# A change to a kernel

A Trainium2 kernel in raw Bass. Each change is traced through the code before it is run; then its result is given, and at the end why.

## The inputs

From the reference program:

~~~python
D_MODEL = 1024
BATCH = 1
SEQ = 1024
DEPTH = 1
HEAD_DIM = 64
ROPE_THETA = 10000.0
NORM_EPS = 1e-6
NEG_INF = -1e30
BIG = 1e4
NSA_HEADS = 8
NSA_KV_HEADS = 2
NSA_GROUP = NSA_HEADS // NSA_KV_HEADS
CMP_BLOCK = 32
CMP_STRIDE = 16
CMP_HIDDEN = 256
SLC_BLOCK = 64
SLC_TOPN = 8
SLC_LOCAL = 2
WINDOW = 512
NSA_QCHUNK = 64
DSA_HEADS = 8
IDX_HEADS = 4
IDX_DIM = 64
DSA_TOPK_MAX = 256
DSA_QCHUNK = 128
D_FF = -(-8 * D_MODEL // (3 * 256)) * 256
IN_SPLIT = (
    NSA_HEADS * HEAD_DIM,
    NSA_KV_HEADS * HEAD_DIM,
    NSA_KV_HEADS * HEAD_DIM,
    NSA_KV_HEADS * HEAD_DIM,
    NSA_KV_HEADS * HEAD_DIM,
    NSA_KV_HEADS * HEAD_DIM,
    NSA_KV_HEADS * HEAD_DIM,
    3 * NSA_HEADS,
    DSA_HEADS * HEAD_DIM,
    HEAD_DIM,
    HEAD_DIM,
    IDX_HEADS * IDX_DIM,
    IDX_DIM,
    IDX_HEADS,
    2 * D_MODEL,
)
D_IN = sum(IN_SPLIT)
kernel_name = 'hybrid_nsa_dsa_gated_block'
_drawn_inputs = setup_inputs
def setup_inputs(seed: int = 0) -> dict:
    key = jax.random.key(seed)
    ks = jax.random.split(key, 17)
    f32 = jnp.float32
    def w(k, shape, fan_in):
        return jax.random.normal(k, shape, f32) * fan_in ** -0.5
    def gain(k, shape):
        return 1.0 + 0.05 * jax.random.normal(k, shape, f32)
    return {
        'x': jax.random.normal(ks[0], (BATCH, SEQ, D_MODEL), f32),
        'norm_mix': gain(ks[1], (DEPTH, D_MODEL)),
        'w_in': w(ks[2], (DEPTH, D_MODEL, D_IN), D_MODEL),
        'cmp_pos_k': 0.1 * jax.random.normal(ks[3], (DEPTH, CMP_BLOCK, HEAD_DIM), f32),
        'cmp_w1_k': w(ks[4], (DEPTH, CMP_BLOCK * HEAD_DIM, CMP_HIDDEN), CMP_BLOCK * HEAD_DIM),
        'cmp_w2_k': w(ks[5], (DEPTH, CMP_HIDDEN, HEAD_DIM), CMP_HIDDEN),
        'cmp_pos_v': 0.1 * jax.random.normal(ks[6], (DEPTH, CMP_BLOCK, HEAD_DIM), f32),
        'cmp_w1_v': w(ks[7], (DEPTH, CMP_BLOCK * HEAD_DIM, CMP_HIDDEN), CMP_BLOCK * HEAD_DIM),
        'cmp_w2_v': w(ks[8], (DEPTH, CMP_HIDDEN, HEAD_DIM), CMP_HIDDEN),
        'w_branch_nsa': w(ks[9], (DEPTH, NSA_HEADS * HEAD_DIM, D_MODEL), NSA_HEADS * HEAD_DIM),
        'w_branch_dsa': w(ks[10], (DEPTH, DSA_HEADS * HEAD_DIM, D_MODEL), DSA_HEADS * HEAD_DIM),
        'w_out': w(ks[11], (DEPTH, D_MODEL, D_MODEL), D_MODEL),
        'norm_ffn': gain(ks[12], (DEPTH, D_MODEL)),
        'w_gate': w(ks[13], (DEPTH, D_MODEL, D_FF), D_MODEL),
        'w_up': w(ks[14], (DEPTH, D_MODEL, D_FF), D_MODEL),
        'w_down': w(ks[15], (DEPTH, D_FF, D_MODEL), D_FF),
        'norm_final': gain(ks[16], (D_MODEL,)),
    }
def setup_inputs(seed=0):
    import zlib
    import numpy as np
    out = dict(_drawn_inputs(seed))
    spreads = {}
    factors = {'norm_mix': 3.323, 'cmp_pos_k': 8.0, 'cmp_pos_v': 3.856, 'norm_ffn': 3.703}
    for name, (base, spread) in spreads.items():
        noise = np.random.default_rng([zlib.crc32(name.encode()), seed]).standard_normal(out[name].shape)
        drawn = base * np.exp(spread * noise) if base else spread * noise
        out[name] = __import__('jax').numpy.asarray(drawn.astype(out[name].dtype))
    for name, factor in factors.items():
        out[name] = (out[name] * factor).astype(out[name].dtype)
    return out
~~~

## The kernel

This version passes the check below. Parts that the changes do not touch are left out, as marked.

~~~python
from contextlib import ExitStack
import concourse.bass as bass
import numpy as np
from concourse import mybir
F32 = mybir.dt.float32
F32R = mybir.dt.float32r
BF16 = mybir.dt.bfloat16
I32 = mybir.dt.int32
ALU = mybir.AluOpType
ACT = mybir.ActivationFunctionType
X = mybir.AxisListType.X
P = 128
HD = 64
NEG = -1e30
# ... lines 15 to 18 left out
def hybrid_block(nc, A, out, scratch):
    _, S, D = A["x"].shape
    FF = A["w_gate"].shape[2]
    NT, KT, FT = S // P, D // P, FF // P
    HALF, HT = S // 2, S // 2 // P
    H, KV, G = 8, 2, 4
    IH = 4
    TOPK = 256
    WIN = 512
    SLC, NSLC, TOPN = 64, S // 64, 8
    CSTR, CBLK = 16, 32
    NW = (S - CBLK) // CSTR + 1
    JP = CBLK // 2
    HH = A["cmp_w1_k"].shape[2] // P
    off = np.cumsum([0, 512, 128, 128, 128, 128, 128, 128, 24, 512, 64, 64, 256, 64, 4]).tolist()
    (_, o_kc, _, _, _, o_kwn, _, _, o_qb, o_kb, _, _, _, _, o_gm) = off
    IDX, QB, CMP, WKV, QA = "idx", "qb", "cmp", "win", "qa"
    ORDER = [IDX, QB, CMP, WKV, QA]
    COLS = {IDX: (o_kb, o_gm - o_kb), QB: (o_qb, 512), CMP: (o_kc, 512), WKV: (o_kwn, 280), QA: (0, 512)}
# ... lines 38 to 40 left out
    GROUPS = {IDX: [4, 4], QB: [4, 4], CMP: [4, 2], WKV: [4], QA: [4, 4]}
# ... lines 42 to 45 left out
    def sem(name):
        return ctx.enter_context(nc.semaphore(name))
    def sb(stack, name, shape, dt=F32):
        return stack.enter_context(nc.sbuf_tensor(name, shape, dt))
    base, mix = ExitStack(), ExitStack()
# ... lines 51 to 67 stand in the diff
    bit_try = sb(mix, "bit_try", [P, 8], I32)
# ... lines 69 to 75 stand in the diff
    xTh = sb(one, "xTh", [P, KT, S], F32R)
# ... lines 77 to 85 stand in the diff
    ro = [sb(one, f"roped{n}", [P, 512]) for n in range(2)]
    blk = [sb(one, f"blocks{n}", [P, 8, P], F32R) for n in range(2)]
    kcvc = [sb(one, f"kcvc{n}", [P, 2 * P]) for n in range(2)]
    cosT = sb(one, "cosT", [P, NT, HD])
    sinT = sb(one, "sinT", [P, NT, HD])
# ... lines 91 to 95 left out
    with ExitStack() as s:
        iqT = sb(s, "iqT", [P, IH, S], F32R)
        ikT = sb(s, "ikT", [P, 2, S], F32R)
    with ExitStack() as s:
        tq = [sb(s, f"turned{n}", [P, 8, P], F32R) for n in range(2)]
        gst = [sb(s, f"gate_out{n}", [P, 512]) for n in range(2)]
        tk_gt = sb(s, "above", [P, S])
# ... lines 103 to 131 stand in the diff
    c_p = sb(work, "c_p", [P, H, 64])
    c_pT = sb(work, "c_pT", [P, 4, P])
    c_st = sb(work, "c_st", [P, 4, H])
    pg = sb(work, "p_group", [P, KV, 68])
    bs = sb(work, "blk_score", [P, KV, NSLC])
# ... lines 137 to 145 left out
    psum_r = sb(work, "psum_r", [P, 3, NT, H])
    work.close()
    att.close()
    mix.close()
    late = ExitStack()
# ... lines 151 to 168 stand in the diff
        sg = [sb(s, f"silu{n}", [P, HALF]) for n in range(2)]
        af = [sb(s, f"act{n}", [P, HALF]) for n in range(2)]
    hn = [sb(late, f"hn{n}", [P, D]) for n in range(2)]
    gain2 = sb(late, "gain2", [P, D])
    late.close()
    base.close()
    psA = ctx.enter_context(nc.psum_tensor("psA", [P, 4, 512], F32))
    psT = ctx.enter_context(nc.psum_tensor("psT", [P, 4, 512], F32))
    psA2, psT2 = (ps[:].rearrange("p (a b) c -> p a (b c)", a=2) for ps in (psA, psT))
# ... lines 178 to 181 left out
    items1 = sum((chunk_items(w_in, *COLS[c]) for c in ORDER), [])
# ... lines 183 to 190 left out
    items2 = [[(w[:, :, P * j:P * (j + 1)], 512 * n, KT // 2, P) for n, w in enumerate((wa, wb))]
# ... lines 192 to 198 left out
    Z_STEPS, G_STEPS = 8 * len(ORDER), 4 * KT
# ... lines 200 to 205 left out
    class Ring:
# ... lines 207 to 220 left out
        def load(self, sp, n):
            if n >= RAW:
                sp.wait_ge(self.lo_done, n - RAW + 1)
            for src, at, k, w in self.items[n]:
                dst = self.raw[n % RAW][:, at:at + k * w].rearrange("p (k w) -> p k w", k=k)
                sp.dma_start(dst, src).then_inc(self.raw_in[n % RAW], 16)
        def split_hi(self, act, n):
            act.wait_ge(self.raw_in[n % RAW], self.landed[n])
            if n >= RING:
                act.wait_ge(*self.gone[n - RING])
            u = self.used(n)
            nc.scalar.copy(self.hi[n % RING][:, 0:u], self.raw[n % RAW][:, 0:u]).then_inc(self.hi_done, 1)
        def split_lo(self, pool, n):
            pool.wait_ge(self.hi_done, n + 1)
            u = self.used(n)
            nc.gpsimd.tensor_tensor(self.lo[n % RING][:, 0:u], self.raw[n % RAW][:, 0:u],
                                    self.hi[n % RING][:, 0:u].bitcast(F32), ALU.subtract).then_inc(self.lo_done, 1)
# ... lines 238 to 240 left out
    w1 = Ring("w1", items1, free1, raw1, hi1, lo1)
    w2 = Ring("w2", items2, free2, raw2, hi2, lo2)
    zsteps = [(c, i) for c in ORDER for i in range(NT)]
    turned = nth([(q, g) for q, (c, i) in enumerate(zsteps) for g in range(len(GROUPS[c]))])
    spills = nth([q for q, (c, i) in enumerate(zsteps) if c != IDX])
    cmps = nth([q for q, (c, i) in enumerate(zsteps) if c == CMP])
# ... lines 247 to 257 stand in the diff
        return i + 1 - n, n
    def seg(n):
        return [(c, min(c + 512, n * P)) for c in range(0, n * P, 512)]
    E_LAG, T_LAG, V_LAG, F_LAG, Y_LAG = 1, 2, 3, 4, 6
    STEPS6 = len(units) + Y_LAG + 2
    C_BIAS, C_MAX, C_EXP, C_SUM, C_RECIP, C_TURN, C_RANK, C_OUT = 1, 2, 4, 5, 6, 8, 8, 9
    def at(u):
# ... lines 265 to 271 stand in the diff
        a, i, h = at(u - Y_LAG)
        return (a, i) if a in ("slc", "dsa") and h == H - 1 else None
    groups6, opened = [], []
    for u in range(STEPS6):
        a, i, h = at(u - T_LAG)
        if a:
            groups6 += [("p", u - T_LAG, g) for g in range(len(seg(keys_of(a, i)[1])))]
# ... lines 279 to 284 stand in the diff
        if y_of(u):
            groups6.append(("y", *y_of(u)))
# ... lines 287 to 293 stand in the diff
    ysteps = nth([k for k in groups6 if k[0] == "y"])
    groups_y = list(ysteps)
    consts = sem("consts")
    x_in = [sem(f"x_in{n}") for n in range(XR)]
    table_in = sem("table_in")
    sq_done, var_done, sd_done, xs_done = sem("sq"), sem("var"), sem("sd"), sem("xs")
    xt_ps, xh_done, xl_done = sem("xt_ps"), sem("xh"), sem("xl")
    z_ps, z_out, rope_done = sem("z_ps"), sem("z_out"), sem("rope")
    bh_done, bl_done = sem("blk_hi"), sem("blk_lo")
    zt_ps, zt_out = sem("zt_ps"), sem("zt_out")
    spilled = [sem(f"spilled{n}") for n in range(2)]
    id_ps, relu_done, sc_done = sem("id_ps"), sem("relu"), sem("score_sum")
    g_ps, g_out = sem("g_ps"), sem("g_out")
    g_stored = [sem(f"g_stored{n}") for n in range(2)]
# ... lines 308 to 315 stand in the diff
    t_ps, t_act, t_dve = sem("t_ps"), sem("t_act"), sem("t_dve")
    cm_done, cs_out, cr_done, ce_done, cp_done, sb_done = sem("cmp_max"), sem("cs_out"), sem("cmp_recip"), sem("ce"), sem("cp"), sem("slc_bias_done")
    pv_ps, o_out, y_done, yh_done = sem("pv_ps"), sem("o_out"), sem("y_added"), sem("yh")
    gl_in = [sem(f"gl_in{n}") for n in range(2)]
    m_ps, m_done, mh_done, ml_done = sem("m_ps"), sem("m_done"), sem("mh"), sem("ml")
    xl_in = [sem(f"xl_in{n}") for n in range(2)]
    o_ps, h_done = sem("o_ps"), sem("h_done")
    gain_in = sem("gain_in")
    hq_done, hv_done, hd_done, hn_done = sem("hq"), sem("hv"), sem("hd"), sem("hn_done")
    ht_ps, hh_done, hl_done = sem("ht_ps"), sem("hh"), sem("hl")
    f_ps, sg_done, af_done, ah_done, al_done = sem("f_ps"), sem("sg"), sem("af"), sem("ah"), sem("al")
    d_ps, d_done, out_ready, stored = sem("d_ps"), sem("d_done"), sem("out_ready"), sem("stored")
    qD = {"nsa": scratch["q_nsa"], "dsa": scratch["q_dsa"]}
    kD = {"slc": scratch["k_slc"], "win": scratch["k_win"]}
    gD = scratch["gates"]
    for n in range(len(items1)):
        if n < NCH:
            ch, a = n // 4, n % 4
# ... lines 334 to 336 left out
    w2.gone = [(m_ps, 2 * j + 2) for j in range(KT)]
# ... lines 338 to 341 left out
    for t in range(2):
        for f in range(FT):
            w2.gone += [(f_ps, FT * t + f + 1)] * 2
        for n in range(2):
            w2.gone += [(w2.freed, frees + a + 1) for a in range(FT // 2 - 1)] + [(d_ps, 8 * t + 4 * n + 4)]
            frees += FT // 2 - 1
    block = ctx.enter_context(nc.Block())
    def tok(i):
        return slice(P * i, P * (i + 1))
# ... lines 351 to 357 stand in the diff
            for u in range(2):
                for j in range(2):
                    last = eng.tensor_tensor(
                        xc[n][HD * u:HD * (u + 1), 8 * j:8 * j + 8, g, 0:NW], src[:, u::2, j:j + NW],
                        posc[n][HD * g:HD * (g + 1), CSTR * j + u:CSTR * (j + 1):2].unsqueeze(2).to_broadcast([HD, 8, NW]),
                        ALU.add)
                    last.then_inc(done, 1)
    def evac_p(eng, copy, v, act_side):
        a, i, h = at(v)
        for g, (c0, c1) in enumerate(seg(keys_of(a, i)[1])):
            key = ("p", v, g)
            if by_act(key) != act_side:
                continue
            eng.wait_ge(t_ps, g6[key] + 1)
            if v >= 2:
                eng.wait_ge(pv_ps, v - 1)
            copy(pT[v % 2][:, c0 // P:c1 // P, :].rearrange("p k t -> p (k t)"), psT[:, g6[key] % 2, 0:c1 - c0])\
                .then_inc(t_act if act_side else t_dve, 1)
    @block.sync
    def _(sp):
# ... lines 378 to 392 left out
        def spill(q):
# ... lines 394 to 396 left out
            sp.wait_ge(zt_out, turned[q, 0] if c in (CMP, WKV) else turned[q, 1])
# ... lines 398 to 401 left out
            else:
                dst, src = kD["slc" if c == CMP else "win"][:, :, tok(i)], t[:, 0:4, :]
            sp.dma_start(dst, src.bitcast(F32)).then_inc(spilled[n % 2], 16)
        for q in range(Z_STEPS + 3):
            if q < Z_STEPS:
                for n in w1.due(q, RAW + RING):
# ... lines 408 to 447 stand in the diff
            for n in w2.due(m - 2, RAW + RING):
                w2.load(sp, n)
            if m >= 2:
                sp.wait_ge(m_done, m - 1)
# ... lines 452 to 486 left out
    def _(pool):
        total = [0]
        def made(ins):
            ins.then_inc(consts, 1)
            total[0] += 1
            pool.wait_ge(consts, total[0])
# ... lines 493 to 499 left out
        made(pool.memset(winb[:], 0.0))
        select(winb[:, WIN:WIN + P], ALU.is_ge, NEG, 0, 1, [[-1, P]])
        select(winb[:, 0:P], ALU.is_gt, NEG, 0, -1, [[1, P]])
        made(pool.memset(cmpb[:], 0.0))
# ... lines 504 to 515 stand in the diff
        select(free_blk[:], ALU.is_ge, 0.0, -2 * SLC, 1, [[P, NT], [-SLC, NSLC]])
        made(pool.memset(free_blk[:, :, 0:1], 0.0))
        made(pool.memset(set_blk[:], BIG))
        select(set_blk[:], ALU.is_ge, NEG, 0, 1, [[P, NT], [-SLC, NSLC]])
# ... lines 520 to 524 left out
        def then(ins):
            ins.then_inc(pool_seq, 1)
            seq[0] += 1
            pool.wait_ge(pool_seq, seq[0])
        def block_scores(i):
# ... lines 530 to 534 left out
            for k in (2, 3, 4):
                then(nc.gpsimd.tensor_tensor(bs[:], bs[:], pg[:, :, k:k + 64:4], ALU.add))
            then(nc.gpsimd.tensor_tensor(bs[:], bs[:], free_blk[:, i, :].unsqueeze(1).to_broadcast([P, KV, NSLC]), ALU.mult))
            nc.gpsimd.tensor_tensor(bs[:], bs[:], set_blk[:, i, :].unsqueeze(1).to_broadcast([P, KV, NSLC]), ALU.add)\
                .then_inc(bs_done, 1)
# ... lines 540 to 546 stand in the diff
            then(last)
            for a in range(KV):
                last = nc.gpsimd.tensor_tensor(slcb[:, a, w - P:w], slcb[:, a, w - P:w], causal[:, S - P:S], ALU.add)
            last.then_inc(sb_done, 1)
        for u in range(STEPS6):
# ... lines 552 to 564 left out
            i = cmp_tile(u, C_RANK)
            if i is not None and i >= TOPN // 2:
                block_bias(i)
            a, i, h = at(u - F_LAG)
# ... lines 569 to 578 stand in the diff
        a_ = nc.scalar
        for b in range(2):
            for i in range(HT * b, HT * (b + 1)):
                act.wait_ge(x_in[i % XR], 16 * (i // XR + 1))
# ... lines 583 to 587 left out
            a_.activation(stat[:, 2, HT * b:HT * b + HT], stat[:, 1, HT * b:HT * b + HT], ACT.Sqrt).then_inc(sd_done, 1)
# ... lines 589 to 595 left out
        def z_evac(q):
            c, i = zsteps[q]
            ps = psA[:, q % 4, :]
# ... lines 599 to 601 left out
            if c == IDX:
                a_.copy(zs[q % 2][:, 0:448], ps[:, 0:448])
                a_.copy(v_b[:, i, :], ps[:, 64:128])
                last = a_.activation(iw[:, i, :], ps[:, 448:452], ACT.Copy, scale=IH ** -0.5)
            elif c == CMP:
# ... lines 607 to 610 left out
                last = a_.copy(kcvc[q % 2][:, P:2 * P], ps[:, P:2 * P])
            elif c == WKV:
                a_.copy(zs[q % 2][:, 0:128], ps[:, 0:128])
                a_.copy(v_win[:, i, :], ps[:, 128:256])
                last = a_.activation(nsa_gate[:, i, :], ps[:, 256:280], ACT.Sigmoid)
            else:
                last = a_.copy(zs[q % 2][:], ps)
# ... lines 618 to 632 left out
        def turned_out(q):
            c, i = zsteps[q]
            for g, n in enumerate(GROUPS[c]):
                k = turned[q, g]
                ps = psT[:, (NA + k - 1) % 4, :].rearrange("p (b t) -> p b t", b=4)
# ... lines 638 to 641 left out
                if c == IDX and g == 0:
                    a_.copy(kbT[:, :, tok(i)], ps[:, 0:2, :])
                    last = a_.copy(iqT[:, 0:2, tok(i)], ps[:, 2:4, :])
                elif c == IDX:
                    a_.copy(iqT[:, 2:4, tok(i)], ps[:, 0:2, :])
                    last = a_.copy(ikT[:, :, tok(i)], ps[:, 2:4, :])
                elif c == CMP and g == 1:
                    last = a_.copy(kcvcT[:, :, tok(i)], ps[:, 0:2, :])
                else:
# ... lines 651 to 653 left out
                    last = a_.copy(tq[s_ % 2][:, 4 * g:4 * g + 4, :], ps)
# ... lines 655 to 666 left out
        for v, (i, h) in enumerate(iunits):
            act.wait_ge(id_ps, v + 1)
            ps = psA2[:, v % 2, 0:P * (i + 1)]
            a_.activation(ps, ps, ACT.Relu, scale=HD ** -0.5).then_inc(relu_done, 1)
        act.wait_ge(id_ps, len(iunits))
        stage2(NT, Z_STEPS)
        for g in range(G_STEPS):
            for n in w1.due(Z_STEPS + g, RING):
                w1.split_hi(act, n)
            act.wait_ge(g_ps, g + 1)
# ... lines 677 to 695 stand in the diff
                if i >= 1:
                    act.wait_ge(t_ps, g6["co", i - 1, 0] + 1)
                a_.copy(c_pT[:].rearrange("p a t -> p (a t)"), psT[:, g6["cp", i, 0] % 2, :]).then_inc(t_act, 1)
            if y_of(u - 1):
                key = ("y", *y_of(u - 1))
                act.wait_ge(t_ps, g6[key] + 1)
                a_.copy(yTh["dsa" if key[1] == "dsa" else "nsa"][:, :, tok(key[2])],
                        psT[:, g6[key] % 2, :].rearrange("p (k t) -> p k t", k=4)).then_inc(yh_done, 1)
            v = u - E_LAG
            a, i, h = at(v)
            if a:
                n = P * keys_of(a, i)[1]
                act.wait_ge(s_done, v + 1)
                if v >= PR:
                    b, j, _ = at(v - PR)
                    act.wait_ge(t_ps, g6["p", v - PR, len(seg(keys_of(b, j)[1])) - 1] + 1)
# ... lines 712 to 715 left out
            if at(v)[0]:
                evac_p(act, a_.copy, v, True)
            i = cmp_tile(u, C_EXP)
            if i is not None:
                act.wait_ge(cs_out, i + 1)
# ... lines 721 to 727 stand in the diff
                w2.split_hi(act, n)
            act.wait_ge(m_done, m + 1)
            j, half = m // 2, m % 2
            a_.copy(mTh[:, j, HALF * half:HALF * (half + 1)], mf[m % 2][:]).then_inc(mh_done, 1)
        def squared(r, i, scratch):
            if r == 0 and i >= 1:
                act.wait_ge(hq_done, i)
            a_.activation(scratch, hrow[:, i, :], ACT.Square, accum_out=hstat[:, r, 0, i:i + 1]).then_inc(hq_done, 1)
        def root(r, c, n):
            act.wait_ge(hv_done, n)
            a_.activation(hstat[:, r, 2, c], hstat[:, r, 1, c], ACT.Sqrt).then_inc(hd_done, 1)
# ... lines 739 to 800 left out
    def _(pe):
        def three(ps, pairs, start=True, stop=True):
# ... lines 803 to 856 left out
        def scores(ps, q_, k_hi, k_lo, n):
            for c0, c1 in seg(n):
                pe.matmul(ps[:, c0:c1], q_, k_hi[:, c0:c1], start=True, stop=False)
                mm = pe.matmul(ps[:, c0:c1], q_, k_lo[:, c0:c1], start=False, stop=True)
            return mm
        stage2(0, NT)
        pe.wait_ge(zt_out, turned[NT - 1, 1])
        pe.wait_ge(z_out, NT)
        for v, (i, h) in enumerate(iunits):
            if v >= 2:
                pe.wait_ge(sc_done, v - 1)
            scores(psA2[:, v % 2, :], iqT[:, h, tok(i)], ikT[:, 0, :], ikT[:, 1, :], i + 1).then_inc(id_ps, 1)
        stage2(NT, Z_STEPS)
        for g in range(G_STEPS):
            n, half = NCH + g // 2, slice(HALF * (g % 2), HALF * (g % 2 + 1))
            pe.wait_ge(w1.lo_done, n + 1)
            if g < 4:
                pe.wait_ge(z_out, Z_STEPS - 3 + g)
            else:
                pe.wait_ge(g_out, g - 3)
            hi, lo = w1.parts(n, KT)
# ... lines 878 to 904 stand in the diff
                before = groups6[n - 2]
                pe.wait_ge(*((t_act, act_took[before]) if by_act(before) else (t_dve, dve_took[before])))
            return psT[:, n % 2, :]
        def accumulator(key):
            n = o6[key]
            if n >= 2:
                pe.wait_ge(o_out, o_took[opened[n - 2]])
            return psT[:, 2 + n % 2, :]
        for u in range(STEPS6):
            v = u - T_LAG
            a, i, h = at(v)
            if a:
                pe.wait_ge(p_done, v + 1)
                for g, (c0, c1) in enumerate(seg(keys_of(a, i)[1])):
# ... lines 919 to 937 stand in the diff
            v = u - V_LAG
            a, i, h = at(v)
            if a:
                k0, n = keys_of(a, i)
                for g in range(len(seg(n))):
                    key = ("p", v, g)
                    pe.wait_ge(*((t_act, act_took[key]) if by_act(key) else (t_dve, dve_took[key])))
                bank = accumulator((a, i)) if h == 0 else psT[:, 2 + o6[a, i] % 2, :]
                for k in range(n):
                    if a == "dsa":
                        val = v_b[:, k0 + k, :]
                    else:
# ... lines 950 to 958 stand in the diff
                    pe.matmul(ps, q_, kcm[:, h // G, 0, :], start=True, stop=False)
                    mm = pe.matmul(ps, q_, kcm[:, h // G, 1, :], start=False, stop=True)
                mm.then_inc(t_ps, 1)
            i = cmp_tile(u, C_TURN)
            if i is not None:
                pe.wait_ge(cp_done, i + 1)
                turn4(group(("cp", i, 0)), [c_p[:, 2 * n:2 * n + 2, :].rearrange("p a w -> p (a w)") for n in range(4)])\
                    .then_inc(t_ps, 1)
            i = cmp_tile(u, C_OUT)
            if i is not None:
                pe.wait_ge(t_act, act_took["cp", i, 0])
                bank = group(("co", i, 0))
                for n in range(4):
                    mm = pe.matmul(bank[:, P * n:P * (n + 1)], c_pT[:, n, :], vbd[:, 2 * n // G, :], start=True, stop=True)
                mm.then_inc(t_ps, 1)
# ... lines 974 to 980 left out
        for m in range(M_STEPS):
# ... lines 982 to 985 left out
            hi, lo = w2.parts(j, KT)
            for b, set_ in enumerate(("nsa", "dsa")):
                mm = three(psA[:, 2 * (m % 2) + b, :],
# ... lines 989 to 1075 left out
    def _(dve):
        v_ = nc.vector
# ... lines 1078 to 1082 left out
        def then(ins):
            ins.then_inc(dve_seq, 1)
            seq[0] += 1
            dve.wait_ge(dve_seq, seq[0])
# ... lines 1087 to 1191 left out
        def selection():
            then(v_.tensor_tensor(bit_try[:, R], bit_cur[:, R], bit_flip[:, R], ALU.bitwise_xor))
            for n, i in enumerate(TK):
# ... lines 1195 to 1202 left out
                last = v_.tensor_scalar(score_of(i), tk_gt[:, 0:w], 1.0, -NEG, ALU.subtract, ALU.mult)
                last.then_inc(tk_done, 1)
                dve.wait_ge(tk_done, n + 1)
# ... lines 1206 to 1212 left out
            if q % 2 == 0 and bit >= 0:
                bisect(bit)
                bit -= 1
        while bit >= 0:
# ... lines 1217 to 1236 stand in the diff
                dve.wait_ge(consts, N_CONST6)
            v_.tensor_tensor(c_s[:], heads(psT[:, g6["cs", i, 0] % 2, :], H),
                             cmpb[:, i, :].unsqueeze(1).to_broadcast([P, H, 64]), ALU.add).then_inc(t_dve, 1)
        def cmp_max(i):
            dve.wait_ge(t_dve, dve_took["cs", i, 0])
# ... lines 1242 to 1253 left out
        def block_ranks(i):
            dve.wait_ge(bs_done, i - TOPN // 2 + 1)
            for a in range(KV):
# ... lines 1257 to 1259 left out
                last = v_.tensor_tensor(cmp_b[:, a], other, own, ALU.is_equal)
            then(last)
            for a in range(KV):
                last = v_.tensor_tensor(cmp_b[:, a], cmp_b[:, a], lower[:], ALU.mult)
# ... lines 1264 to 1269 left out
        def unit_scores(u):
# ... lines 1271 to 1281 left out
            dve.wait_ge(s_ps, u + 1)
            if u >= 2:
                dve.wait_ge(p_done, u - 1)
            v_.tensor_tensor_reduce(out=s_sb[u % 2][:, 0:w], in0=psA2[:, u % 2, 0:w], in1=bias, scale=-(HD ** -0.5),
                                    scalar=3e38, op0=ALU.add, op1=ALU.min,
                                    accum_out=nmax[:, BR[a], i, h:h + 1]).then_inc(s_done, 1)
        def row_recip(a, i):
            dve.wait_ge(p_done, units.index((a, i, H - 1)) + 1)
# ... lines 1290 to 1294 left out
        def scaled(a, i):
            ps = heads(psT[:, 2 + o6[a, i] % 2, :], H)
            r = psum_r[:, BR[a], i, :].unsqueeze(2).to_broadcast([P, H, HD])
            dve.wait_ge(dve_seq, rowed[a, i])
# ... lines 1299 to 1309 stand in the diff
            n = ysteps["y", "slc", i]
            dve.wait_ge(t_ps, g6["co", i, 0] + 1)
            if n > 2:
                dve.wait_ge(t_ps, g6[groups_y[n - 3]] + 1)
            v_.tensor_tensor(heads(ya[(n - 1) % 2][:], H), heads(psT[:, g6["co", i, 0] % 2, :], H),
# ... lines 1315 to 1320 stand in the diff
                cmp_out(cmp_tile(u - 1, C_OUT))
            if y_of(u - 1):
                a, i = y_of(u - 1)
                key, set_ = ("y", a, i), "dsa" if a == "dsa" else "nsa"
                dve.wait_ge(yh_done, ysteps[key])
                v_.tensor_tensor(yTl[set_][:, :, tok(i)], psT[:, g6[key] % 2, :].rearrange("p (k t) -> p k t", k=4),
                                 yTh[set_][:, :, tok(i)].bitcast(F32), ALU.subtract).then_inc(t_dve, 1)
# ... lines 1328 to 1452 left out
def kernel(**inputs):
# ... lines 1454 to 1460 left out
    A = {name: nc.dram_tensor(f"in_{name}_dram", a.shape, F32, kind="ExternalInput").ap() for name, a in arrays.items()}
    out = nc.dram_tensor("out_dram", (1, seq, d), F32, kind="ExternalOutput").ap()
    nt = seq // P
    scratch = {name: nc.dram_tensor(f"scratch_{name}", shape, F32, kind="Internal").ap() for name, shape in {
# ... lines 1465 to 1469 left out
~~~

## The check

Each version is built for the chip and then run in the instruction-level simulator with its race detector on. The run must end, and the outputs must be finite and agree with the reference within bounds. A version can fail by a data race, a semaphore race, a deadlock, NaN or inf, wrong values, a read of memory that it has not written, or a refusal by the build. The simulator fills memory that was never written with NaN and refuses most reads of bytes that still belong to an earlier tile. The race detector takes semaphore waits and drains, with what follows from them, as order. Queue order serves between TensorE's matmuls and transposes, except in the row-tile case below; on another engine it does not order a compute instruction's write after an earlier compute instruction's read, whatever the distance. It also counts as data races, when nothing orders them, two engines on one PSUM bank and 32-partition quadrant, reads included; two matmuls from different row tiles of one tiling mode into one bank and quadrant; and two Pool instructions in which different Q7 cores both read or both write the same 16 partitions, the cores being counted from each operand's start partition. A wait on an engine's compute instruction covers its earlier compute instructions. Most reads of SBUF or PSUM bytes last written under another tensor's name are refused, padding included.

## Change 1, to the kernel above

~~~diff
--- before.py
+++ after.py
@@ -51,17 +51,17 @@
     ident = sb(base, "ident", [P, P])
     stat = sb(base, "stat", [P, 5, 8])
     hstat = sb(base, "h_stat", [P, 2, 5, NT])
+    kbT = sb(mix, "kbT", [P, 2, S], F32R)
+    v_b = sb(mix, "v_b", [P, NT, HD])
+    TK = list(range(TOPK // P, NT))
+    sc_at = {i: sum(P * (m + 1) for m in TK if m < i) for i in TK}
+    score = sb(mix, "score", [P, sum(P * (i + 1) for i in TK)])
     causal = sb(mix, "causal_bias", [P, S], BF16)
     winb = sb(mix, "window_bias", [P, WIN + P], BF16)
     cmpb = sb(mix, "cmp_bias", [P, NT, 64])
-    kbT = sb(mix, "kbT", [P, 2, S], F32R)
-    v_b = sb(mix, "v_b", [P, NT, HD])
     v_slc = sb(mix, "v_slc", [P, NT, KV * HD])
     v_win = sb(mix, "v_win", [P, NT, KV * HD])
     nsa_gate = sb(mix, "nsa_gate", [P, NT, 3 * H])
-    TK = list(range(TOPK // P, NT))
-    sc_at = {i: sum(P * (m + 1) for m in TK if m < i) for i in TK}
-    score = sb(mix, "score", [P, sum(P * (i + 1) for i in TK)])
     iw = sb(mix, "iw", [P, NT, IH])
     bit_cur = sb(mix, "bit_cur", [P, 8], I32)
     bit_flip = sb(mix, "bit_flip", [P, 8], I32)
@@ -69,7 +69,9 @@
     bit_keep = sb(mix, "bit_keep", [P, 8], I32)
     count = sb(mix, "count", [P, 8])
     need = sb(mix, "need", [P, 8])
-    kcvcT = sb(mix, "kcvcT", [P, 2, S])
+    with ExitStack() as s:
+        kcvcT = sb(s, "kcvcT", [P, 2, S])
+    slcb = sb(mix, "slc_bias", [P, KV, S])
     def score_of(i):
         return score[:, sc_at[i]:sc_at[i] + P * (i + 1)]
     one = ExitStack()
@@ -77,9 +79,9 @@
     xTl = sb(one, "xTl", [P, KT, S], F32R)
     RAW, RING = 2, 4
     def ring_memory(stack, tag):
-        return ([sb(stack, f"{tag}_raw{n}", [P, 1024]) for n in range(RAW)],
-                [sb(stack, f"{tag}_hi{n}", [P, 1024], F32R) for n in range(RING)],
-                [sb(stack, f"{tag}_lo{n}", [P, 1024], F32R) for n in range(RING)])
+        raw = [sb(stack, f"{tag}_raw{n}", [P, 1024]) for n in range(RAW)]
+        pairs = [[sb(stack, f"{tag}_{part}{n}", [P, 1024], F32R) for part in ("hi", "lo")] for n in range(RING)]
+        return raw, [hi for hi, _ in pairs], [lo for _, lo in pairs]
     raw1, hi1, lo1 = ring_memory(one, "w1")
     zs = [sb(one, f"z{n}", [P, 512]) for n in range(2)]
     rot = sb(one, "rotated", [P, 512])
@@ -103,29 +105,28 @@
         tk_eq = sb(s, "equal", [P, S])
         tk_cum = sb(s, "equal_so_far", [P, S])
     one.close()
+    att = ExitStack()
     with ExitStack() as s:
-        w1c = [sb(s, f"cmp_w1_{n}", [P, JP, HH * P]) for n in "kv"]
         w2c = [sb(s, f"cmp_w2_{n}", [P, HH, 2, HD]) for n in "kv"]
         posc = [sb(s, f"cmp_pos_{n}", [P, CBLK]) for n in "kv"]
         xc = [sb(s, f"cmp_x_{n}", [P, JP, KV, 64]) for n in "kv"]
         hid_k = sb(s, "cmp_hid_k", [P, HH, KV * 64])
         hid_v = sb(s, "cmp_hid_v", [P, HH, KV, 2, 64])
-    att = ExitStack()
-    yTh = {"nsa": sb(att, "yTh_nsa", [P, KT // 2, S], F32R)}
-    yTl = {"nsa": sb(att, "yTl_nsa", [P, KT // 2, S], F32R)}
+    yTh, yTl = {}, {}
+    for set_ in ("nsa", "dsa"):
+        yTh[set_] = sb(att, f"yTh_{set_}", [P, KT // 2, S], F32R)
+        yTl[set_] = sb(att, f"yTl_{set_}", [P, KT // 2, S], F32R)
     with ExitStack() as s:
-        kT = {"slc": sb(s, "kT_slc", [P, KV, 2, S], F32R), "win": sb(s, "kT_win", [P, KV, 2, S], F32R)}
-    yTh["dsa"] = sb(att, "yTh_dsa", [P, KT // 2, S], F32R)
-    yTl["dsa"] = sb(att, "yTl_dsa", [P, KT // 2, S], F32R)
+        w1c = [sb(s, f"cmp_w1_{n}", [P, JP, HH * P]) for n in "kv"]
+    kT = {a: sb(att, f"kT_{a}", [P, KV, 2, S], F32R) for a in ("slc", "win")}
     work = ExitStack()
+    s_sb = [sb(work, f"s{n}", [P, S]) for n in range(2)]
+    qt = [sb(work, f"q{n}", [P, H, P], F32R) for n in range(2)]
     kcm = sb(work, "k_cmp", [P, KV, 2, 64], F32R)
     vbd = sb(work, "v_cmp", [P, KV, P])
-    qt = [sb(work, f"q{n}", [P, H, P], F32R) for n in range(2)]
-    s_sb = [sb(work, f"s{n}", [P, S]) for n in range(2)]
     PR = 3
     p_sb = [sb(work, f"p{n}", [P, S]) for n in range(PR)]
     pT = [sb(work, f"pT{n}", [P, NT, P]) for n in range(2)]
-    slcb = sb(work, "slc_bias", [P, KV, S])
     ya = [sb(work, f"ya{n}", [P, H * HD]) for n in range(2)]
     yt = sb(work, "ytmp", [P, H * HD])
     c_s = sb(work, "c_s", [P, H, 64])
@@ -151,18 +152,18 @@
     raw2, hi2, lo2 = ring_memory(late, "w2")
     hrow = sb(late, "h", [P, NT, D])
     with ExitStack() as s:
-        sb(s, "skip_y", [P, 11008])
+        sb(s, "skip_y", [P, 11 * S])
         mTh = sb(s, "mTh", [P, KT, S], F32R)
         mTl = sb(s, "mTl", [P, KT, S], F32R)
         gl = [sb(s, f"gates{n}", [P, 2, HALF]) for n in range(2)]
-        ma = sb(s, "ma", [P, HALF])
-        mb = sb(s, "mb", [P, HALF])
+        with ExitStack() as s7:
+            ma = sb(s7, "ma", [P, HALF])
+            mb = sb(s7, "mb", [P, HALF])
+        squares = sb(s, "squares", [P, D])
         mf = [sb(s, f"merged{n}", [P, HALF]) for n in range(2)]
         xl = [gl[n][:, 0, :] for n in range(2)]
     hTh = sb(late, "hTh", [P, KT, HALF], F32R)
     hTl = sb(late, "hTl", [P, KT, HALF], F32R)
-    with ExitStack() as s:
-        squares = sb(s, "squares", [P, D])
     aTh = sb(late, "aTh", [P, FT, HALF], F32R)
     aTl = sb(late, "aTl", [P, FT, HALF], F32R)
     with ExitStack() as s:
@@ -247,11 +248,12 @@
     NA = 2 * NT
     LAST = len(zsteps) - 1
     iunits = [(i, h) for i in TK for h in range(IH)]
-    units = []
+    units = [("dsa", i, h) for i in range(NT) for h in range(H)]
+    ND = len(units)
     for i in range(NT):
         units += [("win", i, h) for h in range(H)] + [("slc", i, h) for h in range(H)]
-    NU = len(units)
-    units += [("dsa", i, h) for i in range(NT) for h in range(H)]
+    CH_AT, CK_AT = 32, 34
+    W2_AT = [ND + 64, ND + 72]
     BR = {"slc": 0, "win": 1, "dsa": 2}
     def keys_of(a, i):
         n = min(i + 1, WIN // P + 1) if a == "win" else i + 1
@@ -265,7 +267,7 @@
         return units[u] if 0 <= u < len(units) else (None, None, None)
     def cmp_tile(u, stage):
         for i in range(NT):
-            if u - stage == (16 * i - 6 if i else 0):
+            if u - stage == ND + 16 * i - 6:
                 return i
         return None
     def y_of(u):
@@ -279,6 +281,10 @@
         a, i, h = at(u - V_LAG)
         if a and h == 0:
             opened.append((a, i))
+        if u == CH_AT:
+            groups6.append(("ch", 0, 0))
+        if u == CK_AT:
+            groups6.append(("ck", 0, 0))
         for key, stage in (("cs", 0), ("cp", C_TURN), ("co", C_OUT)):
             if cmp_tile(u, stage) is not None:
                 groups6.append((key, cmp_tile(u, stage), 0))
@@ -287,7 +293,7 @@
     g6 = {k: n for n, k in enumerate(groups6)}
     o6 = {k: n for n, k in enumerate(opened)}
     def by_act(key):
-        return key[0] == "cp" or (key[0] == "p" and (key[1] + key[2]) % 2 == 0)
+        return key[0] in ("ch", "cp") or (key[0] == "p" and (key[1] + key[2]) % 2 == 0)
     act_took = nth([k for k in groups6 if by_act(k)])
     dve_took = nth([k for k in groups6 if not by_act(k)])
     o_took = nth(opened)
@@ -308,8 +314,8 @@
     bs_done, rank_done = sem("blk_score_done"), sem("rank_done")
     dve_seq, pool_seq = sem("dve_seq"), sem("pool_seq")
     tk_done = sem("topk_bias")
-    cw_in, cx_k, cx_v = sem("cw_in"), sem("cx_k"), sem("cx_v")
-    ch_ps, ch_out, ck_ps, ck_hi, c_done = sem("ch_ps"), sem("ch_out"), sem("ck_ps"), sem("ck_hi"), sem("c_done")
+    cw_in, pos_in, cx_k, cx_v = sem("cw_in"), sem("pos_in"), sem("cx_k"), sem("cx_v")
+    ck_hi = sem("ck_hi")
     kT_in = sem("kT_in")
     q_in = [sem(f"q_in{n}") for n in range(2)]
     s_ps, s_done, p_done = sem("s_ps"), sem("s_done"), sem("p_done")
@@ -351,7 +357,7 @@
     def heads(ap, n):
         return ap.rearrange("p (h d) -> p h d", h=n)
     N_CONST1 = 9
-    N_CONST6 = N_CONST1 + 1 + 11
+    N_CONST6 = N_CONST1 + 2 + 11
     def windows(eng, n, done):
         for g in range(KV):
             src = kcvcT[HD * g:HD * (g + 1), n, :].rearrange("p (c s) -> p s c", s=CSTR)
@@ -408,40 +414,55 @@
                     w1.load(sp, n)
             if q >= 3:
                 spill(q - 3)
+        def load_q(k):
+            set_, i = ("dsa", k) if k < NT else ("nsa", k - NT)
+            if k >= 2:
+                sp.wait_ge(s_ps, 8 * (k - 1) if k <= NT + 1 else ND + 16 * (k - 1 - NT))
+            sp.dma_start(qt[k % 2][:].rearrange("p h t -> p (h t)").bitcast(F32), qD[set_][i])\
+                .then_inc(q_in[k % 2], 16)
+        def first_queries():
+            for n in range(2):
+                sp.wait_ge(spilled[n], 16 * len([s for s in spills.values() if (s - 1) % 2 == n]))
+            load_q(0)
+            load_q(1)
         for g in range(G_STEPS):
             for n in w1.due(Z_STEPS + g, RAW + RING):
                 w1.load(sp, n)
+            if g == 4:
+                sp.wait_ge(zt_ps, len(turned))
+                first_queries()
             sp.wait_ge(g_out, g + 1)
             sp.dma_start(gD[g // 2, :, HALF * (g % 2):HALF * (g % 2 + 1)], gst[g % 2][:])\
                 .then_inc(g_stored[g % 2], 16)
         sp.wait_ge(g_ps, G_STEPS)
-        sp.wait_ge(w1.lo_done, len(items1))
-        sp.wait_ge(bl_done, Z_STEPS)
-        sp.wait_ge(zt_ps, len(turned))
-        sp.wait_ge(rope_done, Z_STEPS)
+        for n, kv in enumerate("kv"):
+            for r in range(2):
+                sp.dma_start(posc[n][HD * r:HD * (r + 1), :], A[f"cmp_pos_{kv}"][0].rearrange("j d -> d j"),
+                             allow_slow_non_contiguous=True).then_inc(pos_in, 16)
         for n, kv in enumerate("kv"):
             sp.dma_start(w1c[n][:], A[f"cmp_w1_{kv}"][0].rearrange("(j p) c -> p j c", p=P)).then_inc(cw_in, 16)
             for r in range(2):
                 sp.dma_start(w2c[n][:, :, r, :], A[f"cmp_w2_{kv}"][0].rearrange("(a p) d -> p a d", p=P))\
                     .then_inc(cw_in, 16)
-                sp.dma_start(posc[n][HD * r:HD * (r + 1), :], A[f"cmp_pos_{kv}"][0].rearrange("j d -> d j"),
-                             allow_slow_non_contiguous=True).then_inc(cw_in, 16)
-        for n in range(2):
-            sp.wait_ge(spilled[n], 16 * len([s for s in spills.values() if (s - 1) % 2 == n]))
-            sp.wait_ge(g_stored[n], 16 * (G_STEPS // 2))
-        sp.wait_ge(c_done, 1)
-        sp.wait_ge(tk_done, len(TK))
-        for a in ("slc", "win"):
-            sp.dma_start(kT[a][:].rearrange("p a b s -> p (a b) s").bitcast(F32), kD[a]).then_inc(kT_in, 16)
-        for k in range(2 * NT):
-            set_, i = ("nsa", k) if k < NT else ("dsa", k - NT)
-            if k >= 2:
-                sp.wait_ge(s_ps, 16 * (k - 1) if k <= NT + 1 else NU + 8 * (k - 1 - NT))
-            sp.dma_start(qt[k % 2][:].rearrange("p h t -> p (h t)").bitcast(F32), qD[set_][i])\
-                .then_inc(q_in[k % 2], 16)
+        for k in range(2, 2 * NT):
+            load_q(k)
+            if k == CK_AT // 8 + 1:
+                sp.wait_ge(t_dve, dve_took["ck", 0, 0])
+                for a in ("win", "slc"):
+                    sp.dma_start(kT[a][:].rearrange("p a b s -> p (a b) s").bitcast(F32), kD[a]).then_inc(kT_in, 16)
+            if k == NT + 3:
+                sp.wait_ge(s_done, ND)
+                sp.wait_ge(pv_ps, ND)
+                w2.load(sp, 0)
+                w2.load(sp, 1)
+            if k == 2 * NT - 1:
+                w2.load(sp, 2)
+                w2.load(sp, 3)
         sp.wait_ge(pv_ps, len(units))
         sp.wait_ge(t_dve, len(dve_took))
-        for n in range(RAW + RING):
+        for n in range(2):
+            sp.wait_ge(g_stored[n], 16 * (G_STEPS // 2))
+        for n in range(2 * RAW, RAW + RING):
             w2.load(sp, n)
         sp.dma_start(gain2[:], A["norm_ffn"][0:1, :].to_broadcast([P, D])).then_inc(gain_in, 16)
         for m in range(M_STEPS):
@@ -504,12 +525,14 @@
         select(cmpb[:], ALU.is_ge, NEG, 1 - CBLK, 1, [[P, NT], [-CSTR, 64]])
         for n in range(len(items1)):
             w1.split_lo(pool, n)
-        pool.wait_ge(cw_in, 16 * 10)
+        pool.wait_ge(g_ps, G_STEPS)
+        pool.wait_ge(pos_in, 16 * 4)
         pool.wait_ge(zt_out, len(turned))
-        pool.wait_ge(z_out, Z_STEPS)
-        made(pool.memset(xc[1][:, :, :, NW:64], 0.0))
-        windows(nc.gpsimd, 1, cx_v)
-        pool.wait_ge(c_done, 1)
+        for n, done in ((0, cx_k), (1, cx_v)):
+            made(pool.memset(xc[n][:, :, :, NW:64], 0.0))
+            windows(nc.gpsimd, n, done)
+            pool.wait_ge(done, 8)
+        pool.wait_ge(tk_done, len(TK))
         made(pool.memset(lower[:], 1.0))
         select(lower[:], ALU.is_gt, 0.0, 0, 0, [[1, NSLC], [-1, NSLC]])
         made(pool.memset(free_blk[:], 1.0))
@@ -540,7 +563,7 @@
         def block_bias(i):
             n, w = 2 * (i + 1), P * (i + 1)
             pool.wait_ge(rank_done, i - TOPN // 2 + 1)
-            pool.wait_ge(s_done, 16 * i)
+            pool.wait_ge(s_done, ND + 16 * i)
             for a in range(KV):
                 last = nc.gpsimd.tensor_copy(slcb[:, a, 0:w].rearrange("p (j s) -> p j s", s=SLC),
                                       rk[:, a, 0:n].unsqueeze(2).to_broadcast([P, n, SLC]))
@@ -569,10 +592,13 @@
             if a in ("win", "slc") and h == H - 1:
                 y = ya[(ysteps["y", "slc", i] - 1) % 2]
                 pool.wait_ge(o_out, o_took[a, i])
-                pool.wait_ge(y_done, o_took[a, i] - 1)
+                if o_took[a, i] > NT + 1:
+                    pool.wait_ge(y_done, o_took[a, i] - NT - 1)
                 pool.wait_ge(t_dve, dve_took["co", i, 0])
                 nc.gpsimd.tensor_tensor(y[:], y[:], yt[:], ALU.add).then_inc(y_done, 1)
-        for n in range(len(items2)):
+            if u in W2_AT:
+                w2.split_lo(pool, W2_AT.index(u))
+        for n in range(len(W2_AT), len(items2)):
             w2.split_lo(pool, n)
     @block.scalar
     def _(act):
@@ -677,19 +703,20 @@
             if g >= 2:
                 act.wait_ge(g_stored[g % 2], 16 * (g // 2))
             a_.activation(gst[g % 2][:], psA[:, g % 4, :], ACT.Sigmoid).then_inc(g_out, 1)
-        act.wait_ge(g_ps, G_STEPS)
-        for hh in range(HH):
-            act.wait_ge(ch_ps, hh + 1)
-            a_.activation(hid_k[:, hh, :], psA[:, hh, 0:P], ACT.Gelu_apprx_tanh).then_inc(ch_out, 1)
-        for hh in range(HH):
-            act.wait_ge(ch_ps, HH + hh + 1)
-            for r in range(2):
-                last = a_.activation(hid_v[:, hh, :, r, :], psA[:, HH + hh, 0:P].rearrange("p (g w) -> p g w", g=KV),
-                                     ACT.Gelu_apprx_tanh)
-            last.then_inc(ch_out, 1)
-        act.wait_ge(ck_ps, 1)
-        a_.copy(kcm[:, :, 0, :], psT[:, 0, 0:P].rearrange("p (g w) -> p g w", g=KV)).then_inc(ck_hi, 1)
         for u in range(STEPS6):
+            if u - 1 == CH_AT:
+                act.wait_ge(t_ps, g6["ch", 0, 0] + 1)
+                ps = psT[:, g6["ch", 0, 0] % 2, :].rearrange("p (n a g w) -> p n a g w", n=2, a=HH, g=KV)
+                a_.activation(hid_k[:].rearrange("p a (g w) -> p a g w", g=KV), ps[:, 0], ACT.Gelu_apprx_tanh)
+                for r in range(2):
+                    last = a_.activation(hid_v[:, :, :, r, :], ps[:, 1], ACT.Gelu_apprx_tanh)
+                last.then_inc(t_act, 1)
+            if u - 1 == CK_AT:
+                act.wait_ge(t_ps, g6["ck", 0, 0] + 1)
+                a_.copy(kcm[:, :, 0, :], psT[:, g6["ck", 0, 0] % 2, 0:P].rearrange("p (g w) -> p g w", g=KV))\
+                    .then_inc(ck_hi, 1)
+            if u in W2_AT:
+                w2.split_hi(act, W2_AT.index(u))
             i = cmp_tile(u - 1, C_TURN)
             if i is not None:
                 act.wait_ge(t_ps, g6["cp", i, 0] + 1)
@@ -721,7 +748,8 @@
                 if i > TOPN // 2:
                     act.wait_ge(bs_done, i - TOPN // 2)
                 a_.activation(c_p[:], c_s[:], ACT.Exp, scale=HD ** -0.5).then_inc(ce_done, 1)
-        for n in range(RING):
+        act.wait_ge(pv_ps, len(units))
+        for n in range(len(W2_AT), RING):
             w2.split_hi(act, n)
         for m in range(M_STEPS):
             for n in w2.due(m, RING):
@@ -878,27 +906,7 @@
             three(psA[:, g % 4, :], [((hi[:, k, :], lo[:, k, :]), (xTh[:, k, half], xTl[:, k, half]))
                                      for k in range(KT)]).then_inc(g_ps, 1)
         pe.wait_ge(g_out, G_STEPS)
-        pe.wait_ge(cw_in, 16 * 10)
-        for n, done in ((0, cx_k), (1, cx_v)):
-            pe.wait_ge(done, 8)
-            for hh in range(HH):
-                for j in range(JP):
-                    mm = pe.matmul(psA[:, HH * n + hh, 0:P], w1c[n][:, j, P * hh:P * (hh + 1)],
-                                   xc[n][:, j, :, :].rearrange("p g w -> p (g w)"), start=(j == 0), stop=(j == JP - 1))
-                mm.then_inc(ch_ps, 1)
         pe.wait_ge(zt_out, len(turned))
-        pe.wait_ge(ch_out, HH)
-        for hh in range(HH):
-            mm = pe.matmul(psT[:, 0, 0:P], w2c[0][:, hh, :, :].rearrange("p r d -> p (r d)"), hid_k[:, hh, :],
-                           start=(hh == 0), stop=(hh == HH - 1))
-        mm.then_inc(ck_ps, 1)
-        pe.wait_ge(ch_out, 2 * HH)
-        for g in range(KV):
-            for hh in range(HH):
-                mm = pe.matmul(psT[:, 1 + g, 0:HD], hid_v[:, hh, g, :, :].rearrange("p r w -> p (r w)"),
-                               w2c[1][:, hh, 0, :], start=(hh == 0), stop=(hh == HH - 1))
-            mm.then_inc(ck_ps, 1)
-        pe.wait_ge(c_done, 1)
         def group(key):
             n = g6[key]
             if n >= 2:
@@ -919,19 +927,19 @@
                     turn4(group(("p", v, g)), [p_sb[v % PR][:, c:c + P] for c in range(c0, c1, P)]).then_inc(t_ps, 1)
             a, i, h = at(u)
             if a:
-                if u == 0:
+                if u == ND:
                     pe.wait_ge(kT_in, 32)
                 if u >= 2:
                     pe.wait_ge(s_done, u - 1)
                 k0, n = keys_of(a, i)
                 cols = slice(P * k0, P * (k0 + n))
                 if a == "dsa":
-                    k = NT + i
-                    pe.wait_ge(q_in[k % 2], 16 * (k // 2 + 1))
-                    mm = scores(psA2[:, u % 2, :], qt[k % 2][:, h, :], kbT[:, 0, cols], kbT[:, 1, cols], n)
+                    if h == 0:
+                        pe.wait_ge(q_in[i % 2], 16 * (i // 2 + 1))
+                    mm = scores(psA2[:, u % 2, :], qt[i % 2][:, h, :], kbT[:, 0, cols], kbT[:, 1, cols], n)
                 else:
                     if a == "win" and h == 0:
-                        pe.wait_ge(q_in[i % 2], 16 * (i // 2 + 1))
+                        pe.wait_ge(q_in[i % 2], 16 * ((NT + i) // 2 + 1))
                     kk = kT[a]
                     mm = scores(psA2[:, u % 2, :], qt[i % 2][:, h, :], kk[:, h // G, 0, cols], kk[:, h // G, 1, cols], n)
                 mm.then_inc(s_ps, 1)
@@ -950,9 +958,33 @@
                         val = (v_slc if a == "slc" else v_win)[:, k0 + k, HD * (h // G):HD * (h // G + 1)]
                     mm = pe.matmul(bank[:, HD * h:HD * (h + 1)], pT[v % 2][:, k, :], val, start=(k == 0), stop=(k == n - 1))
                 mm.then_inc(pv_ps, 1)
+            if u == CH_AT:
+                pe.wait_ge(cw_in, 16 * 6)
+                bank = group(("ch", 0, 0))
+                for n, done in ((0, cx_k), (1, cx_v)):
+                    pe.wait_ge(done, 8)
+                    for hh in range(HH):
+                        for j in range(JP):
+                            mm = pe.matmul(bank[:, P * (HH * n + hh):P * (HH * n + hh + 1)], w1c[n][:, j, P * hh:P * (hh + 1)],
+                                           xc[n][:, j, :, :].rearrange("p g w -> p (g w)"),
+                                           start=(j == 0), stop=(j == JP - 1))
+                mm.then_inc(t_ps, 1)
+            if u == CK_AT:
+                pe.wait_ge(t_act, act_took["ch", 0, 0])
+                bank = group(("ck", 0, 0))
+                for hh in range(HH):
+                    pe.matmul(bank[:, 0:P], w2c[0][:, hh, :, :].rearrange("p r d -> p (r d)"), hid_k[:, hh, :],
+                              start=(hh == 0), stop=(hh == HH - 1))
+                for g in range(KV):
+                    for hh in range(HH):
+                        mm = pe.matmul(bank[:, P + HD * g:P + HD * (g + 1)], hid_v[:, hh, g, :, :].rearrange("p r w -> p (r w)"),
+                                       w2c[1][:, hh, 0, :], start=(hh == 0), stop=(hh == HH - 1))
+                mm.then_inc(t_ps, 1)
             i = cmp_tile(u, 0)
             if i is not None:
-                pe.wait_ge(q_in[i % 2], 16 * (i // 2 + 1))
+                pe.wait_ge(q_in[i % 2], 16 * ((NT + i) // 2 + 1))
+                if i == 0:
+                    pe.wait_ge(t_dve, dve_took["ck", 0, 0])
                 bank = group(("cs", i, 0))
                 for h in range(H):
                     ps, q_ = bank[:, HD * h:HD * (h + 1)], qt[i % 2][:, h, :]
@@ -1217,20 +1249,6 @@
             bisect(bit)
             bit -= 1
         selection()
-        dve.wait_ge(cw_in, 16 * 10)
-        dve.wait_ge(zt_out, len(turned))
-        then(v_.memset(xc[0][:, :, :, NW:64], 0.0))
-        windows(v_, 0, cx_k)
-        then(v_.memset(vbd[:], 0.0))
-        dve.wait_ge(ck_hi, 1)
-        v_.tensor_tensor(kcm[:, :, 1, :], psT[:, 0, 0:P].rearrange("p (g w) -> p g w", g=KV),
-                         kcm[:, :, 0, :].bitcast(F32), ALU.subtract)
-        dve.wait_ge(ck_ps, 1 + KV)
-        for g in range(KV):
-            for r in range(2):
-                rows = slice(HD * r, HD * (r + 1))
-                last = v_.tensor_copy(vbd[rows, g, HD * r:HD * (r + 1)], psT[rows, 1 + g, 0:HD])
-        last.then_inc(c_done, 1)
         def cmp_bias(i):
             dve.wait_ge(t_ps, g6["cs", i, 0] + 1)
             if i == 0:
@@ -1299,11 +1317,12 @@
             dve.wait_ge(pv_ps, units.index((a, i, H - 1)) + 1)
             if a == "dsa":
                 n = ysteps["y", a, i]
-                dve.wait_ge(t_ps, g6[groups_y[n - 3]] + 1)
+                if n > 2:
+                    dve.wait_ge(t_ps, g6[groups_y[n - 3]] + 1)
                 target = ya[(n - 1) % 2]
             else:
-                if o_took[a, i] > 1:
-                    dve.wait_ge(y_done, o_took[a, i] - 1)
+                if o_took[a, i] > NT + 1:
+                    dve.wait_ge(y_done, o_took[a, i] - NT - 1)
                 target = yt
             v_.tensor_tensor(heads(target[:], H), ps, r, ALU.mult).then_inc(o_out, 1)
         def cmp_out(i):
@@ -1315,6 +1334,17 @@
                              nsa_gate[:, i, 0:H].unsqueeze(2).to_broadcast([P, H, HD]), ALU.mult).then_inc(t_dve, 1)
         rowed, c_summed = {}, {}
         for u in range(STEPS6):
+            if u - 1 == CK_AT:
+                then(v_.memset(vbd[:], 0.0))
+                dve.wait_ge(ck_hi, 1)
+                bank = psT[:, g6["ck", 0, 0] % 2, :]
+                v_.tensor_tensor(kcm[:, :, 1, :], bank[:, 0:P].rearrange("p (g w) -> p g w", g=KV),
+                                 kcm[:, :, 0, :].bitcast(F32), ALU.subtract)
+                for g in range(KV):
+                    for r in range(2):
+                        rows = slice(HD * r, HD * (r + 1))
+                        last = v_.tensor_copy(vbd[rows, g, HD * r:HD * (r + 1)], bank[rows, P + HD * g:P + HD * (g + 1)])
+                last.then_inc(t_dve, 1)
             if cmp_tile(u, C_BIAS) is not None:
                 cmp_bias(cmp_tile(u, C_BIAS))
             if cmp_tile(u - 1, C_OUT) is not None:
~~~

### Trace

1. Hunks in order.
 - `mix` is reordered: `kbT`, `v_b`, `score` come first; `slcb` takes the bytes of `kcvcT`.
 - The w1/w2 rings interleave hi and lo.
 - The compression buffers move to the start of `att`, then `yTh`/`yTl`; `w1c` lies under `kT`; `work` starts with `s_sb`, `qt`, `kcm`, `vbd`.
 - `late`: `skip_y` becomes 11*S, `squares` shares with `ma`/`mb`.
 - `units` puts DSA first (ND = 64); groups "ch" and "ck" are added at u = 32 and 34; `W2_AT` = 128, 136.
 - Semaphores: `pos_in` is added, `ch_ps`, `ch_out`, `ck_ps`, `c_done` go; N_CONST6 rises by 1.
 - SP: early queries at g = 4, fewer waits after the gates, `kT` at k = 5, early w2 loads, `g_stored` waits moved to the end.
 - Pool does both `windows`; ACT, PE and DVE take compression inside the unit loop; `y_done` counts are rebased.

2. `mix` against w2. In bytes from its start: `kbT` 0–8192, `v_b` –10240, `score` (33 x 512) –27136, `causal` –29184, `winb` –30464, `cmpb` –32512, `v_slc` –36608, `v_win` –40704. `late` starts at the same place: raw2 is 0–8192, exactly `kbT`; pairs 0 and 1 are 8192–24576, inside `v_b` and `score`. SP loads items 0 and 1 after `sp.wait_ge(s_done, ND)` and `sp.wait_ge(pv_ps, ND)`, which cover every DSA read of those three. Pairs 2 and 3 follow `act.wait_ge(pv_ps, len(units))`. Loads 2 and 3 need lo_done 1 and 2, which Pool gives at u = 128 and 136; SP has loaded q 15 before them. No cycle shows.

3. `slcb` over `kcvcT`: both readers in `windows` are now on Pool, and `pool.wait_ge(done, 8)` stands before any `block_bias`. `windows` increments in its j loop, 2 x 2 x 2 = 8. That wait also separates the 64-partition operands at partition 64 (cores counted from 64) from the next 128-partition memset. Closed.

4. Constants: two memsets of `xc` then 11 match `N_CONST1 + 2 + 11`. `pos_in` gets 4 DMAs, 64; `cw_in` gets 2 + 4 = 6 DMAs, 96, as PE waits.

5. Queries. `load_q(8)` waits s_ps 56; "cs" of tile 0 is at u = 58 and waits q_in[0] at 16*5 = 80, met by k = 0, 2, 4, 6, 8. k = 9 waits 64, after DSA tile 7. k = 10 waits ND+16 = 80, and its "cs" is at u = 90. k = 15 waits ND+96. No circular wait. At k = 5 SP waits for "ck" (DVE at u = 35), while q 5 covers units 40–47.

6. PSUM groups. PE at u = 32: p, scores, PV, ch; the list appends in the same order. "ch" fills columns 128*(0..3) of one bank, each accumulation finished before the next `start`. ACT reads it after `t_ps`. "ck" is read by ACT, then by DVE after `ck_hi`; DVE's last copy increments `t_dve`, and the bank's next user waits `dve_took`. Operand shapes [P,2,2,64] agree. Closed.

7. `y_done`: win 0 has o_took 9, guarded by `> NT + 1`; slc 0 has 10, waits 1; slc 7 has 24, waits 15. Consistent. PE's wait before a "y" turn is left out, so nothing is claimed of it.

8. Layout after `mix`, in KiB from the start of `one`: xTh 0–32, xTl 32–64, raw1 64–72, pairs 72–104, zs 104–108, rot 108–110, ro 110–114, blk 114–122, kcvc 122–124, cosT and sinT 124–128. Lines 91 to 95 are left out. Then comes a stack at 128+d holding `iqT` (16) and `ikT` (8), overlaid by tq 128–136, gst 136–140, tk_gt, tk_eq, tk_cum 140–152, all plus d.
 New: yTh/yTl nsa 0–32, dsa 32–64, kT 64–96, s_sb 96–104, qt 104–112, kcm and vbd 112–114, p_sb 114–126, pT 126–134, ya 134–138, yt 138–140, c_s –142, c_p –144, c_pT –146, then smaller tiles.

9. Early `qt` at g = 4 covers zs, rot and ro[0]. `sp.wait_ge(zt_ps, len(turned))` follows every transpose of `blk`, whose contents come from those buffers; the transpose's own wait is left out, but its operands are their product. The compression inputs go into xTh after `sp.wait_ge(g_ps, G_STEPS)`; PE waits `w1.lo_done` for each gate item, so the dropped `lo_done` wait is implied for `w1c` over raw1 and pairs.
 pT over `tq`: `first_queries` waits all of `spilled`, then q_in carries that to PE and onward. Closed.

10. What of `gst`, which the gate stores read? With d = 0, gst[0] is 136–138, exactly ya[1], and gst[1] is 138–140, exactly yt. The store is `sp.dma_start(gD[...], gst[g % 2][:]).then_inc(g_stored[g % 2], 16)`. For g = 30 and 31 ACT waited `16 * (g // 2)` = 240, so only stores up to 29 are covered. The full 256 was waited by SP before `kT` in the old code; now `sp.wait_ge(g_stored[n], 16 * (G_STEPS // 2))` stands after `pv_ps, len(units)`.

11. Who writes there earlier? `scaled("dsa", 1)` has n = 2 and target ya[1]; DVE writes after `pv_ps` of unit 15. Its chain is q_in, s_ps, s_done, p_done, t_ps, t_dve, pv_ps; g_ps and g_out enter it, `g_stored` at 256 does not. Could a later load on SP's queue prove the store finished? The Trainium skill's page DMA: Bandwidth & Descriptors says completion is not FIFO per issuing engine; q_in says nothing about store 30. Tile 1 needs k = 1, issued at g = 4, before store 14 at all.

12. Does d rescue it? Base is about 1 KiB and `mix` about 48.8, so `one` up to sinT ends near 177.8, and `iqT`/`ikT` bring 201.8. The SBUF page gives about 208 usable, so d is at most about 6. gst is then within 136–146, under ya[1], yt, c_s, c_p or c_pT. All of these are written in the unit loop before the moved wait: c_s by DVE from u = 59, c_p by ACT, c_pT by ACT, yt by DVE. None of the printed waits in those paths covers stores 30 and 31. The suspicion holds for each d.

13. Remaining places: `mTh` at `late` 116 KiB lies past yTl dsa, which ends near 112.8. `skip_y` therefore covers the y tensors beyond hrow. Closed.

14. Ranking: the one fault found is the unordered write over `gst` while its last two stores may still be reading. It does not depend on schedule for a detector that follows waits. Nothing printed gives an earlier deadlock or refusal. The remaining doubt is in left-out lines, which could hold a `g_stored` wait or a different layout. The forecast is a data race between the last gate stores and the attention work tiles.

Verdict before the run: it fails with a data race (chance of passing: 17 in 100).

### Result

The version passed the check.

## Why change 1 passed

A near version failed with a data race:

~~~text
RaceCondition: Single-core race (core 0)
WRITE(mTh) without proper synchronization with prior op READ(yTl_dsa) which is PE instruction #4722, but this WRITE is only synchronized with PE instructions through #4702.
Prior Instruction I-10163 :  PE Matmult out=[dt.float32@psA_set+1536:[[2048, 128], [1, 512]]] in=[dt.float32r@yTl_dsa_set+2560:[[4096, 128], [1, 512]], dt.float32r@w2_hi0_set+768:[[1024, 128], [1, 128]]] start_tensor_calc=False stop_tensor_calc=False tile_size=(128, 128) tile_position=(0, 0) 
Current Instruction I-3277 : ACT TensorCopy wait:S[m_done]>=1 out=[dt.float32r@mTh_set:[[8192, 128], [1, 512]]] in=[dt.float32@merged0_set:[[512, 128], [1, 512]]]  update:S[mh]++1
~~~

From that version to this one:

~~~diff
--- before.py
+++ after.py
@@ -153,12 +153,13 @@
     hrow = sb(late, "h", [P, NT, D])
     with ExitStack() as s:
-        sb(s, "skip_y", [P, 8 * S + 512])
+        sb(s, "skip_y", [P, 11 * S])
         mTh = sb(s, "mTh", [P, KT, S], F32R)
         mTl = sb(s, "mTl", [P, KT, S], F32R)
         gl = [sb(s, f"gates{n}", [P, 2, HALF]) for n in range(2)]
-        ma = sb(s, "ma", [P, HALF])
-        mb = sb(s, "mb", [P, HALF])
+        with ExitStack() as s7:
+            ma = sb(s7, "ma", [P, HALF])
+            mb = sb(s7, "mb", [P, HALF])
+        squares = sb(s, "squares", [P, D])
         mf = [sb(s, f"merged{n}", [P, HALF]) for n in range(2)]
-        squares = sb(s, "squares", [P, D])
         xl = [gl[n][:, 0, :] for n in range(2)]
     hTh = sb(late, "hTh", [P, KT, HALF], F32R)
~~~

The closest place is the merge output over the attention results. In `late`, raw2, the hi/lo pairs and `hrow` take 8 + 32 + 32 = 72 KiB. `sb(s, "skip_y", [P, 11 * S])` adds 44, so `mTh` starts at 116. In the same coordinates `mix` is about 48.8 KiB and the four y tensors 64, so `yTl["dsa"]` spans about 96.8 to 112.8. `mTh` clears it.

In the near version `8 * S + 512` is 34 KiB, which puts `mTh` at 106, if the earlier buffers are the same. ACT's first copy then writes 106–108. The named matmul reads `yTl_dsa_set+2560`, row 2, second half, at about 106.8–108.8. Its output, bank 3, is an m = 1 bank, likely m = 1. `act.wait_ge(m_done, m + 1)` at m = 0 covers only the m = 0 matmuls, so the write may overtake that read. The message says so: the read is PE instruction #4722, and the write is ordered only through #4702. Laying `squares` over `ma`/`mb` keeps the stack at 196 KiB after the larger skip.

The gate stores, which the trace feared, only read `gst`. DVE's `ya[1]` write waits unit 15's `pv_ps`. PE issues that at u = 18, after waiting at u = 16 for query load k = 2, which SP issues behind every gate store. The DMA page says a later descriptor's completion shows that earlier ones on that engine's queue have finished reading. That the checker credits this is likely.

On a chip. No chip run of this version is shown, and a pass in the simulator leaves that open.

The trace in hindsight. Step 11 went wrong. "Tile 1 needs k = 1, issued at g = 4, before store 14 at all" looked only at unit 15's own operands. `V_LAG` is 3, so unit 15's `pv_ps` comes at u = 18, and in program order PE has by then passed `pe.wait_ge(q_in[i % 2], 16 * (i // 2 + 1))` at u = 16 for i = 2. SP issues that load after stores 30 and 31.

The step also cited only "not FIFO". The hazard was a write after a DMA read, and the same page guarantees finished reading to a later descriptor on the same engine and queue. These transfers span 128 partitions, so likely all 16 engines. Lags and page together would have shown it beforehand.

Step 12's "holds for each d" falls with it: the other overlaid tiles are first written later, behind further loads. Step 14's forecast of a data race falls too. Step 13 placed `mTh` correctly and closed the near version's fault.

To carry over. When a buffer is laid over one that a DMA store still reads, trace every wait in program order up to the first overwrite, pipeline lags included. Then ask whether a later load on the same queue and engines, already waited for, proves that read finished.
